# A change to a kernel

A Trainium2 kernel in Tile for eight cores. Each change is traced through the code before it is run; then its result is given, and at the end why.

## The inputs

From the reference program:

~~~python
D_MODEL = 1024
BATCH = 1
SEQ = 1024
DEPTH = 2
GRID_W = 64
CTX_LEN = 256
N_EVEN = (DEPTH + 1) // 2
N_ODD = DEPTH // 2
EPS = 1e-6
ML_HEADS = 4
ML_DK = 64
ML_DV = 128
ML_CHUNK = 64
SC_WIDTH = D_MODEL // 2
CONV_K = 3
HYB_SIZES = (ML_HEADS * ML_DK, ML_HEADS * ML_DK, ML_HEADS * ML_DV, ML_HEADS * ML_DV, 4 * ML_HEADS, SC_WIDTH, SC_WIDTH, SC_WIDTH)
HYB_IN = sum(HYB_SIZES)
HYB_OUT = ML_HEADS * ML_DV + SC_WIDTH
ATT_HEADS = 16
KV_HEADS = 4
HEAD_DIM = 64
ATT_IN = (ATT_HEADS + 2 * KV_HEADS) * HEAD_DIM
Q_BLOCK = 128
ROPE_THETA = 10000.0
MLP_HIDDEN = 4 * D_MODEL
kernel_name = "hybrid_mlstm_conv_gqa_dit_trunk"
_drawn_inputs = setup_float32
def setup_float32(seed: int = 0) -> dict:
    key = jax.random.key(0)
    ks = jax.random.split(key, 20)
    nrm = lambda k, shape, s: jax.random.normal(k, shape, jnp.float32) * s
    d = D_MODEL
    ig_b = nrm(ks[11], (N_EVEN, 2, ML_HEADS), 0.1)
    fg_b = jnp.linspace(3.0, 6.0, ML_HEADS, dtype=jnp.float32)[None, None, :] + nrm(ks[12], (N_EVEN, 2, ML_HEADS), 0.1)
    return {
        "x": nrm(ks[0], (BATCH, SEQ, d), 1.0),
        "c": nrm(ks[1], (BATCH, d), 1.0),
        "ctx": nrm(ks[2], (BATCH, CTX_LEN, d), 1.0),
        "c_ctx": nrm(ks[3], (d,), 1.0),
        "ada_w": nrm(ks[4], (DEPTH, d, 6 * d), d ** -0.5),
        "ada_b": nrm(ks[5], (DEPTH, 6 * d), 0.02),
        "norm1_g": 1.0 + nrm(ks[6], (DEPTH, d), 0.05),
        "norm2_g": 1.0 + nrm(ks[7], (DEPTH, d), 0.05),
        "mlp_w1": nrm(ks[8], (DEPTH, d, MLP_HIDDEN), d ** -0.5),
        "mlp_w2": nrm(ks[9], (DEPTH, MLP_HIDDEN, d), MLP_HIDDEN ** -0.5),
        "hyb_w_in": nrm(ks[10], (N_EVEN, d, HYB_IN), d ** -0.5),
        "hyb_gate_b": jnp.stack([ig_b, fg_b], axis=2).reshape(N_EVEN, 4 * ML_HEADS),
        "mlstm_norm_g": 1.0 + nrm(ks[13], (N_EVEN, ML_HEADS * ML_DV), 0.05),
        "conv_w": nrm(ks[14], (N_EVEN, CONV_K, SC_WIDTH), CONV_K ** -0.5),
        "hyb_w_out": nrm(ks[15], (N_EVEN, HYB_OUT, d), HYB_OUT ** -0.5),
        "att_w_in": nrm(ks[16], (N_ODD, d, ATT_IN), d ** -0.5),
        "q_norm_g": 1.0 + nrm(ks[17], (N_ODD, HEAD_DIM), 0.05),
        "k_norm_g": 1.0 + nrm(ks[18], (N_ODD, HEAD_DIM), 0.05),
        "att_w_out": nrm(ks[19], (N_ODD, ATT_HEADS * HEAD_DIM, d), (ATT_HEADS * HEAD_DIM) ** -0.5),
    }
def setup_float32(seed=0):
    import zlib
    import numpy as np
    out = dict(_drawn_inputs(seed))
    spreads = {}
    factors = {'mlstm_norm_g': 6.503, 'q_norm_g': 8.0, 'k_norm_g': 8.0}
    for name, (base, spread) in spreads.items():
        noise = np.random.default_rng([zlib.crc32(name.encode()), seed]).standard_normal(out[name].shape)
        drawn = base * np.exp(spread * noise) if base else spread * noise
        out[name] = __import__('jax').numpy.asarray(drawn.astype(out[name].dtype))
    for name, factor in factors.items():
        out[name] = (out[name] * factor).astype(out[name].dtype)
    return out
def setup_inputs():
    return {k: jnp.asarray(v).astype(jnp.bfloat16) for k, v in setup_float32(0).items()}
~~~

## The kernel

This version passes the check below. Parts that the changes do not touch are left out, as marked.

~~~python
import numpy as np
import concourse.bass as bass
import concourse.tile as tile
from concourse import mybir
F32 = mybir.dt.float32
BF = mybir.dt.bfloat16
FP = mybir.dt.float16
AF = mybir.ActivationFunctionType
ALU = mybir.AluOpType
AX = mybir.AxisListType
AXES = ("core_a", "core_b", "hbm")
GROUPS = [list(range(8))]
EPS = 1e-6
NT = 10
BIG = 1e30
def input_shard_spec():
    return {
        "ada_w": (None, AXES, None),
        "c": (None, AXES),
        "c_ctx": (AXES,),
    }
def _row(d, n):
    return n if d == 0 else 32 + (n - 2 if n >= 2 else n + 8)
def _back(j):
    return (1, 0)[j] if j < 2 else 11 - j
# ... lines 26 to 53 left out
def kernel(tc, ins, outs):
# ... lines 55 to 57 left out
    t_flags = nc.inline_tensor(flags, name="t_flags")
    t_rope = nc.inline_tensor(rope, name="t_rope")
    nc.scalar.preload_act_table_set("natural_log_exp_and_others")
    from contextlib import ExitStack
    with ExitStack() as es:
        es.enter_context(nc.allow_non_contiguous_dma(reason="small strided loads"))
        es.enter_context(nc.allow_low_precision(reason="fp16 activations"))
        pool = es.enter_context(tc.tile_pool(name="pool", bufs=1))
        rsd = es.enter_context(tc.tile_pool(name="rsd", bufs=2))
        ring = es.enter_context(tc.tile_pool(name="ring", bufs=8))
        PS = bass.MemoryType.PSUM
        esp = es.enter_context(ExitStack())
        psp = esp.enter_context(tc.tile_pool(name="psp", bufs=3, space=PS))
        psf = esp.enter_context(tc.tile_pool(name="psf", bufs=2, space=PS))
        pacc = esp.enter_context(tc.tile_pool(name="pacc", bufs=1, space=PS))
        es0 = es.enter_context(ExitStack())
        p0 = es0.enter_context(tc.tile_pool(name="p0", bufs=1))
        def ps(shape, dt=F32):
            return psp.tile(shape, dt, tag="ps", name="ps")
        def pf(shape, dt=F32):
            return psf.tile(shape, dt, tag="pf", name="pf")
        V, S, G, T = nc.vector, nc.scalar, nc.gpsimd, nc.tensor
        pid_sp = nc.sync.partition_id()
        pid_g = nc.gpsimd.partition_id()
# ... lines 82 to 85 left out
        X0, C0 = ins["x"][0], ins["ctx"][0]
        HW = ins["hyb_w_in"][0].rearrange("(k p) c -> p k c", p=128)
        ownx = p0.tile([128, 1024], BF, name="ownx")
        nc.sync.dma_start(out=ownx[:], in_=X0[bass.ds(pid_sp * 128, 128), :])
        aux = p0.tile([32, 1024], BF, name="aux")
        nc.scalar.dma_start(out=aux[:], in_=C0[bass.ds(pid_s * 32, 32), :])
        csil = p0.tile([128, 2], BF, name="csil")
        G.dma_start(out=csil[:, 0:1], in_=ins["c"][0, :].unsqueeze(1))
        G.dma_start(out=csil[:, 1:2], in_=ins["c_ctx"][:].unsqueeze(1))
        adaw = ring.tile([128, 2048], BF, tag="w", name="adaw0")
        nc.sync.dma_start(out=adaw[:], in_=ins["ada_w"][0, :, 0:2048])
        packt = pool.tile([128, 508], F32, name="packt")
        nc.sync.dma_start(out=packt[:], in_=t_pack[:, :])
        prm = p0.tile([128, 128], BF, name="prm")
        G.dma_start(out=prm[0:16, :], in_=ins["norm1_g"].rearrange("l (k p) -> (l k) p", p=128))
        G.dma_start(out=prm[16:32, :], in_=ins["norm2_g"].rearrange("l (k p) -> (l k) p", p=128))
        G.dma_start(out=prm[32:128, :], in_=ins["ada_b"].rearrange("l (k p) -> (l k) p", p=128))
        wqk = p0.tile([128, 8, 128], BF, name="wqk")
        wnat = p0.tile([128, 8, 68], BF, name="wnat")
        w16 = p0.tile([128, 8, 16], BF, name="w16")
# ... lines 106 to 110 left out
        idf = packt[:, 0:128]
        trif, trib = packt[0:42, 128:170], packt[0:42, 170:212]
        idh = pool.tile([128, 128], FP, name="idh")
        idb = pool.tile([128, 128], BF, name="idb")
        V.tensor_copy(idh[:], idf)
        G.tensor_copy(idb[:], idf)
        onesb = pool.tile([128, 128], BF, name="onesb")
        G.memset(onesb[:], 1.0)
        ones1 = p0.tile([1, 128], F32, name="ones1")
        G.memset(ones1[:], 1.0)
        onesf = pool.tile([128, 128], F32, name="onesf")
        V.memset(onesf[:], 1.0)
        epsv = pool.tile([128, 2], F32, name="epsv")
        V.memset(epsv[:, 0:1], EPS)
        V.memset(epsv[:, 1:2], 1.0)
        eps_c, one_c = epsv[:, 0:1], epsv[:, 1:2]
        def rstd(out, in_, n):
            p = in_.shape[0]
            S.activation(out, in_, AF.Ln, scale=1.0 / n, bias=eps_c[0:p, :])
            S.activation(out, out, AF.Exp, scale=-0.5)
        modv = pool.tile([128, 2, 48, 2], F32, name="modv")
        cols = pool.tile([128, 128], F32, name="cols")
        as0 = p0.tile([128, 32], F32, name="as0")
        ar0 = p0.tile([128, 8, 32], F32, name="ar0")
        sndx = p0.tile([128, 8, 128], FP, name="sndx")
        sndc = p0.tile([128, 8, 32], FP, name="sndc")
        hall = p0.tile([128, 8, 8, 128], FP, name="hall")
        hcx = p0.tile([128, 8, 8, 32], FP, tag="t1", name="hcx")
        def ada_mm(pa, parts):
            o = 0
            for (l, t0, n, w, c0) in parts:
                for i in range(n):
                    T.matmul(pa[:, o:o + 2], w[:, c0 + i * 128:c0 + (i + 1) * 128], sc[:], start=(o == 0), stop=True, skip_group_check=True)
                    o += 2
        def ada_sum(rcv, tot, parts, tag):
            red = p0.tile([128, tot], F32, name="ad" + tag)
            V.tensor_reduce(red[:], rcv[:].rearrange("p r c -> p c r"), AX.X, ALU.add)
            o = 0
            for (l, t0, n, w, c0) in parts:
                V.tensor_tensor(
                    modv[:, l, t0:t0 + n, :],
                    red[:, o:o + 2 * n].rearrange("p (t w) -> p t w", w=2),
                    cols[:, 32 + l * 48 + t0:32 + l * 48 + t0 + n].unsqueeze(2).to_broadcast([128, n, 2]),
                    ALU.add)
                o += 2 * n
        with tc.collective(replica_groups=GROUPS, shared_outs=[ar0[:], hcx[:], hall[:]], sems=3) as cc:
            junk = p0.tile([128, 1024], BF, name="junk")
            junk2 = p0.tile([128, 512], BF, name="junk2")
            ssp = p0.tile([128, 2, 2], F32, name="ssp")
# ... lines 160 to 164 left out
            ss = p0.tile([128, 2], F32, name="ss")
            V.tensor_tensor(ss[:], ssp[:, :, 0], ssp[:, :, 1], ALU.add)
            rs = p0.tile([128, 2], F32, name="rs")
            rstd(rs[:], ss[:], 1024)
            dgx = p0.tile([128, 128], FP, name="dgx")
            dgc = p0.tile([32, 32], FP, name="dgc")
            V.tensor_scalar(dgx[:], idh[:], rs[:, 0:1], None, ALU.mult)
            V.tensor_scalar(dgc[:], idh[0:32, 0:32], rs[0:32, 1:2], None, ALU.mult)
            for k0 in range(0, 8, 3):
                kk = list(range(k0, min(8, k0 + 3)))
                m = len(kk)
                po = ps([128, 3, 160])
                for i, k in enumerate(kk):
                    ksl = slice(k * 128, (k + 1) * 128)
                    T.matmul(po[:, i, 0:128], ownx[:, ksl], dgx[:], start=True, stop=True)
                    T.matmul(po[:, i, 128:160], aux[:, ksl], dgc[:], start=True, stop=True)
                if k0 == 3:
                    V.tensor_copy(sndx[:, k0:k0 + m, :], po[:, 0:m, 0:128])
                else:
                    S.activation(sndx[:, k0:k0 + m, :], po[:, 0:m, 0:128], AF.Copy)
                tail_snd = V.tensor_copy(sndc[:, k0:k0 + m, :], po[:, 0:m, 128:160])
            ce = p0.tile([128, 2], F32, name="ce")
            S.activation(ce[:], csil[:], AF.Exp, scale=-1.0)
            G.tensor_scalar(ce[:], ce[:], 1.0, None, ALU.add)
            V.reciprocal(ce[:], ce[:])
            sc = p0.tile([128, 2], FP, name="sc")
            V.tensor_tensor(sc[:], ce[:], csil[:], ALU.mult)
            part0 = [(0, 0, 16, adaw, 0)]
            pa = pf([128, 32])
            ada_mm(pa, part0)
            V.tensor_copy(as0[:], pa[:])
# ... lines 196 to 202 left out
        def pace(d, on, why):
            tc.add_manual_dep(d.ins, on.ins.name, mybir.DependencyInfo(mybir.DependencyClass.Sync, mybir.DependencyReason.DATA), reason=why)
        def wload(src, shape):
            t = ring.tile(shape, BF, tag="w", name="w")
            d = nc.sync.dma_start(out=t[:], in_=src)
            if len(paced) >= 2:
                pace(d, paced[-2], "pace")
            else:
                pace(d, tail_snd, "pace")
            paced.append(d)
            return t
        halo = p0.tile([4, 1024], BF, name="halo")
        G.dma_start(out=halo[0:1, :], in_=X0[bass.ds((pid_g * 128 + 1023) % 1024, 1), :])
        G.dma_start(out=halo[1:2, :], in_=X0[bass.ds((pid_g * 128 + 128) % 1024, 1), :])
        G.dma_start(out=halo[2:3, :], in_=C0[bass.ds((pid_g * 32 + 255) % 256, 1), :])
        G.dma_start(out=halo[3:4, :], in_=C0[bass.ds((pid_g * 32 + 32) % 256, 1), :])
        gb16 = p0.tile([1, 16], BF, name="gb16")
        G.dma_start(out=gb16[:], in_=ins["hyb_gate_b"][0:1, :])
        prm2 = p0.tile([16, 128], BF, name="prm2")
        G.dma_start(out=prm2[0:4, :], in_=ins["mlstm_norm_g"].rearrange("l (k p) -> (l k) p", p=128))
        G.dma_start(out=prm2[4:16, :], in_=ins["conv_w"][0].rearrange("t (k p) -> (t k) p", p=128))
        flg = p0.tile([128, 2], F32, name="flg")
        G.dma_start(out=flg[:], in_=t_flags[bass.ds(pid_g, 1), :, :].squeeze(0))
        ropet = pool.tile([128, 2, 64], FP, name="ropet")
        G.dma_start(out=ropet[:], in_=t_rope[bass.ds(pid_g * 128, 128), :, :])
        qkg = pool.tile([128, 2, 64], BF, name="qkg")
        G.dma_start(out=qkg[:, 0, :], in_=ins["q_norm_g"][0:1, :].partition_broadcast(128))
        G.dma_start(out=qkg[:, 1, :], in_=ins["k_norm_g"][0:1, :].partition_broadcast(128))
# ... lines 231 to 234 left out
        gb4 = p0.tile([1, 4], F32, name="gb4")
        G.tensor_copy(gb4[:], gb16[:, bass.ds(hd_g, 4, 4)])
        def scale_cols(l, m, g0, name):
            st = pool.tile([128, 8, 2], F32, name=name)
            V.scalar_tensor_tensor(
                st[:], modv[:, l, m * 8:(m + 1) * 8, :], 1.0,
                cols[:, g0:g0 + 8].unsqueeze(2).to_broadcast([128, 8, 2]), ALU.add, ALU.mult)
            return st
        ada_sum(ar0, 32, part0, "0")
        s1 = scale_cols(0, 1, 0, "s1")
        sh16 = p0.tile([128, 8, 2], FP, name="sh16")
        V.tensor_copy(sh16[:], modv[:, 0, 0:8, :])
        wns, wqs = [None] * 2, [None] * 2
        for w in (1, 0):
            eng = V if w == 0 else G
            wns[w] = p0.tile([128, 8, 68], FP, name=f"wns{w}")
            eng.tensor_tensor(wns[w][:], wnat[:], s1[:, :, w:w + 1].to_broadcast([128, 8, 68]), ALU.mult)
            wqs[w] = p0.tile([128, 8, 128], FP, name=f"wqs{w}")
# ... lines 253 to 258 left out
        bn = p0.tile([128, 2, 68], F32, name="bn")
# ... lines 260 to 263 left out
        brow = p0.tile([2, 128], FP, name="brow")
        V.tensor_copy(brow[:], pbq[:])
        hc = p0.tile([128, 8, 256], FP, name="hc")
        V.tensor_copy(hc[:].rearrange("p k (r t) -> p k r t", t=32), hcx[:].rearrange("p r k t -> p k r t"))
        vaug = p0.tile([128, NT, 65], FP, name="vaug")
        G.memset(vaug[:, :, 64:65], 1.0)
        gat = p0.tile([128, 2, 64], F32, name="gat")
# ... lines 271 to 283 left out
        qT = p0.tile([128, 1280], FP, name="qT")
        kT = p0.tile([64, 1280], FP, name="kT")
        for (c0, n) in ((0, 256), (256, 512), (768, 512)):
            w = 1 if c0 == 0 else 0
            pq = ps([128, n])
            for k in range(8):
                if w:
                    rhs = hc[:, k, :]
                else:
                    t0 = (c0 - 256) // 128
                    rhs = hall[:, t0:t0 + 4, k, :]
                T.matmul(pq[:], wqs[w][:, k, :], rhs, start=(k == 0), stop=False)
            T.matmul(pq[:], brow[:], idh[0:2, w:w + 1].to_broadcast([2, n]), start=False, stop=True)
            V.tensor_copy(kT[:, c0:c0 + n], pq[64:128, :])
            S.activation(qT[0:64, c0:c0 + n], pq[0:64, :], AF.Copy, scale=0.125)
            S.activation(qT[64:128, c0:c0 + n], pq[0:64, :], AF.Copy, scale=0.125)
        def sm(shape, name, dt=F32):
            return p0.tile(shape, dt, name=name)
        R = 42
        DIRS = ((0, 1), (32, -1))
# ... lines 304 to 318 left out
        hnz = p0.tile([128, 2, NT, 128], FP, name="hnz")
# ... lines 320 to 364 left out
        MB = sm([128, 128], "MB")
# ... lines 366 to 385 left out
        kw = p0.tile([128, 2, NT, 64], FP, name="kw")
# ... lines 387 to 393 left out
        Call = p0.tile([128, NT, 65], F32, name="Call")
        C16 = p0.tile([128, NT, 2, 65], FP, name="C16")
        G.memset(C16[:], 0.0)
        pU = [pacc.tile([128, 7, 65], F32, tag=f"acc{b}", name="pU") for b in range(2)]
# ... lines 398 to 408 left out
        Dm = p0.tile([128, 2, NT, 128], FP, tag="t1", name="Dm")
        PT = p0.tile([128, 2, NT, 128], FP, name="PT")
        qa = p0.tile([128, 1280], FP, name="qa")
        send = p0.tile([128, 8, 160], FP, name="send")
        dn = p0.tile([128, 2, NT, 2], F32, name="dn")
# ... lines 414 to 456 left out
        hO = p0.tile([128, 8, 164], FP, name="hO")
        xT = rsd.tile([128, 8, 160], F32, tag="rs", name="xT")
# ... lines 459 to 465 left out
        ssh = p0.tile([4, 1], F32, name="ssh")
        S.activation(junk[0:4, :], halo[:], AF.Square, accum_out=ssh[:])
        rstd(ssh[:], ssh[:], 1024)
        dgh = p0.tile([4, 4], FP, name="dgh")
# ... lines 470 to 473 left out
        hl = p0.tile([128, 8, 4], F32, name="hl")
# ... lines 475 to 478 left out
        for k0 in range(0, 8, 3):
# ... lines 480 to 486 left out
        cols2 = pool.tile([128, 16], F32, name="cols2")
# ... lines 488 to 490 left out
        p0b = p0
# ... lines 492 to 495 left out
        HO = ins["hyb_w_out"][0].rearrange("(k p) c -> p k c", p=128)
        Wout = [None, None]
        Wout[1] = wload(HO[:, 4:8, :], [128, 4, 1024])
# ... lines 499 to 501 left out
        Wout[0] = wload(HO[:, 0:4, :], [128, 4, 1024])
        part1 = [(0, 16, 32, a0, 0), (1, 0, 32, a1, 0), (1, 32, 16, a2, 0)]
        as1 = p0.tile([128, 160], F32, name="as1")
        ar1 = p0.tile([128, 8, 160], F32, name="ar1")
        recv = p0.tile([128, 8, 160], FP, name="recv")
# ... lines 507 to 515 left out
        og = p0b.tile([128, 4, 160], F32, name="og")
        cT = p0b.tile([128, 4, 160], FP, name="cT")
        gcs = p0b.tile([128, 4, 164], F32, name="gcs")
        zp = p0b.tile([128, 4, 164], F32, name="zp")
        gbs = p0b.tile([128, 4, 160], F32, name="gbs")
        def ownproj(W, ct, pslice, lo, hi):
            for k in range(8):
                T.matmul(pslice, W[:, k, ct * 128:(ct + 1) * 128], hO[:, k, lo:hi], start=(k == 0), stop=(k == 7))
        for half in range(2):
# ... lines 525 to 541 left out
            V.tensor_scalar(og[:, cs_, 0:128], po_[:, :, 1:129], -1.0, 40.0, ALU.mult, ALU.min)
            V.tensor_scalar(og[:, cs_, 128:160], po_[:, :, 131:163], -1.0, 40.0, ALU.mult, ALU.min)
        for (cix, f) in ((0, 0), (129, 1), (130, 0), (163, 1)):
            V.tensor_scalar(zp[:, :, cix:cix + 1], zp[:, :, cix:cix + 1], flg[:, f:f + 1], None, ALU.mult)
        cv = p0b.tile([128, 4, 162], F32, name="cv")
        for ct in range(4):
            w = lambda k: cols2[:, 4 + k * 4 + ct:5 + k * 4 + ct]
            V.tensor_scalar(cv[:, ct, :], zp[:, ct, 0:162], w(0), None, ALU.mult)
            V.scalar_tensor_tensor(cv[:, ct, :], zp[:, ct, 1:163], w(1), cv[:, ct, :], ALU.mult, ALU.add)
            V.scalar_tensor_tensor(cv[:, ct, :], zp[:, ct, 2:164], w(2), cv[:, ct, :], ALU.mult, ALU.add)
        V.tensor_tensor(cT[:, :, 0:128], cv[:, :, 0:128], gbs[:, :, 0:128], ALU.mult)
        V.tensor_tensor(cT[:, :, 128:160], cv[:, :, 130:162], gbs[:, :, 128:160], ALU.mult)
        S.activation(og[:], og[:], AF.Exp)
        S.activation(og[:], og[:], AF.Ln, bias=one_c)
        S.activation(og[:], og[:], AF.Exp, scale=-1.0)
        for h in range(4):
            V.tensor_scalar(og[:, h, :], og[:, h, :], cols2[:, h:h + 1], None, ALU.mult)
        def accs():
            return [pacc.tile([128, 3, 160], F32, tag=f"acc{b}", name=f"acc{b}") for b in range(3)]
        def region(ac, d, n):
            return ac[d // 3][:, d % 3, 0:n]
        ac = accs()
        for kk in range(4):
# ... lines 565 to 567 left out
        hs = p0b.tile([128, 4, 160], F32, name="hs")
        rv = recv[:].rearrange("p (h d) t -> p h d t", d=2)
        V.tensor_tensor(hs[:], rv[:, :, 0, :], rv[:, :, 1, :], ALU.add)
        hsq = p0b.tile([128, 4, 160], BF, name="hsq")
        S.activation(hsq[:], hs[:], AF.Square)
        hr = p0b.tile([128, 4, 160], F32, name="hr")
        for i in range(2):
            pv = ps([128, 2, 160])
            T.matmul(pv[:], onesb[:], hsq[:, 2 * i:2 * i + 2, :], start=True, stop=True)
            S.activation(hr[:, 2 * i:2 * i + 2, :], pv[:], AF.Ln, scale=1.0 / 128, bias=eps_c)
        S.activation(hr[:], hr[:], AF.Exp, scale=-0.5)
        V.tensor_tensor(og[:], og[:], hr[:], ALU.mult)
        mT = p0b.tile([128, 4, 160], FP, name="mT")
        V.tensor_tensor(mT[:], og[:], hs[:], ALU.mult)
        def res_d(r, l, m, d, n, src, dst):
            V.scalar_tensor_tensor(dst[:, d, 0:128], r[:, 0:128], modv[:, l, m * 8 + d, 0:1], src[:, d, 0:128], ALU.mult, ALU.add)
            if n > 128:
                V.scalar_tensor_tensor(dst[:, d, 128:160], r[:, 128:160], modv[:, l, m * 8 + d, 1:2], src[:, d, 128:160], ALU.mult, ALU.add)
        class Norm:
            def __init__(self, src, n, l, m_sh, g0, m_sc, name):
                self.src, self.n, self.l, self.m_sh, self.name = src, n, l, m_sh, name
                self.s = scale_cols(l, m_sc, g0, "sc" + name)
                self.sq = wk.tile([128, 8, n], BF, tag="nsq", bufs=1, name="nsq")
                self.pv = ps([128, n])
            def square(self, d):
                S.activation(self.sq[:, d, :], self.src[:, d, 0:self.n], AF.Square)
            def add(self, d):
                T.matmul(self.pv[:], onesb[:], self.sq[:, d, :], start=(d == 0), stop=(d == 7))
            def finish(self):
                n, l, src, s = self.n, self.l, self.src, self.s
                rb = wk.tile([128, n], F32, tag="nrb", bufs=1, name="nrb")
                rstd(rb[:], self.pv[:], 1024)
                h = rsd.tile([128, 8, n], FP, tag="h", name="h" + self.name)
                tm = wk.tile([128, 8, n], F32, tag="ntm", bufs=1, name="ntm")
                for k in range(8):
                    sh = modv[:, l, self.m_sh * 8 + k, :]
                    (G if k in (3, 6) else V).tensor_tensor(tm[:, k, :], src[:, k, 0:n], rb[:], ALU.mult)
                    if k in (2, 5, 7):
                        V.tensor_scalar(h[:, k, 0:128], tm[:, k, 0:128], s[:, k, 0:1], sh[:, 0:1], ALU.mult, ALU.add)
                    else:
                        S.activation(h[:, k, 0:128], tm[:, k, 0:128], AF.Identity, scale=s[:, k, 0:1], bias=sh[:, 0:1])
                    if n > 128:
                        G.tensor_scalar(h[:, k, 128:n], tm[:, k, 128:n], s[:, k, 1:2], sh[:, 1:2], ALU.mult, ALU.add)
                return h
        es0.close()
        wk = es.enter_context(tc.tile_pool(name="wk", bufs=3, reuse_waits="tile"))
        p1 = es.enter_context(tc.tile_pool(name="p1", bufs=1, reuse_waits="tile"))
        x1 = rsd.tile([128, 8, 160], F32, tag="rs", name="x1")
        for d in range(8):
            for kk in range(4):
# ... lines 618 to 621 left out
        for d in range(8):
            nm.square(d)
            nm.add(d)
        h2 = nm.finish()
        def mlp_hidden(l, h, n, c, mid):
            W1 = ins["mlp_w1"][l].rearrange("(k p) c -> p k c", p=128)
            w1 = wload(W1[:, :, c * 512:(c + 1) * 512], [128, 8, 512])
            for hh in range(2):
                pm_ = ps([128, 2, n])
                for i in range(2):
                    t = hh * 2 + i
                    for k in range(8):
                        T.matmul(pm_[:, i, :], w1[:, k, t * 128:(t + 1) * 128], h[:, k, :], start=(k == 0), stop=(k == 7))
                rl = wk.tile([128, 2, n], F32, tag="rl", name="rl")
                S.activation(rl[:], pm_[:], AF.Relu)
                V.tensor_tensor(mid[:, 2 * hh:2 * hh + 2, :], rl[:], rl[:], ALU.mult)
        mids = p1.tile([128, 8, 4, 160], BF, tag="mids", name="mids0")
# ... lines 639 to 642 left out
        x2 = rsd.tile([128, 8, 160], F32, tag="rs", name="x2")
# ... lines 644 to 657 left out
        AW = ins["att_w_in"][0].rearrange("(k p) c -> p k c", p=128)
        Wkv = wload(AW[:, :, 1024:1536], [128, 8, 512])
        Wq = [wload(AW[:, :, i * 512:(i + 1) * 512], [128, 8, 512]) for i in range(2)]
        gq = p1.tile([128, 2, 64], FP, name="gqt")
        V.tensor_scalar(gq[:, 0, :], qkg[:, 0, :], 0.125, None, ALU.mult)
        V.tensor_copy(gq[:, 1, :], qkg[:, 1, :])
        rt = p1.tile([128, 2, 2, 64], FP, name="rt")
# ... lines 665 to 671 left out
        def headnorm(src, p, nh, out):
            s3 = src.rearrange("p (h d) -> p h d", d=64)
            hq = wk.tile([128, 8, 64], F32, tag="hq", bufs=2, name="hq")
            S.activation(hq[0:p, 0:nh, :], s3, AF.Square)
            st = wk.tile([128, 8], F32, tag="hst", bufs=2, name="hst")
            V.tensor_reduce(st[0:p, 0:nh], hq[0:p, 0:nh, :], AX.X, ALU.add)
            rstd(st[0:p, 0:nh], st[0:p, 0:nh], 64)
            V.tensor_tensor(out[:], s3, st[0:p, 0:nh].unsqueeze(2).to_broadcast([p, nh, 64]), ALU.mult)
        def rope_(o, nh, gi, name):
            out = p1.tile([128, nh, 64], FP, name="rp" + name)
            tb = wk.tile([128, 8, 64], FP, tag="rpt", bufs=2, name="rpt")
# ... lines 683 to 692 left out
        kall = p1.tile([128, 8, 4, 160], FP, name="kall")
        G.memset(kall[64:128, :, :, :], 1.0)
        vall = p1.tile([128, 8, 324], FP, name="vall")
        qaug = p1.tile([128, 16, 128], FP, name="qaug")
        G.memset(qaug[64:128, :, :], 0.0)
        ksnd = p1.tile([64, 4, 160], FP, name="ksnd")
        vsnd = p1.tile([128, 324], FP, name="vsnd")
        G.memset(vsnd[:, 0:260].rearrange("p (h d) -> p h d", d=65)[:, :, 64:65], 1.0)
        vt = p1.tile([128, 2, 4, 65], FP, name="vt")
        G.memset(vt[:, :, :, 64:65], 1.0)
        with tc.collective(replica_groups=GROUPS, shared_outs=[kall[0:64, :, :, :], vall[:]], sems=2) as cc:
# ... lines 704 to 710 left out
            kn = p1.tile([128, 4, 64], FP, name="kn")
            headnorm(pkv[:, 0:256], 128, 4, kn)
            kr = rope_(kn, 4, 1, "k")
            kcn = p1.tile([32, 4, 64], FP, name="kcn")
            kcg = p1.tile([32, 4, 64], FP, name="kcg")
# ... lines 716 to 729 left out
            vcn = p1.tile([32, 256], FP, name="vcn")
# ... lines 731 to 738 left out
        qn = p1.tile([128, 2, 8, 64], FP, name="qn")
# ... lines 740 to 753 left out
        gN = p1.tile([128, 1024], F32, name="gN")
        for i in range(2):
            p_ = pf([128, 4, 128])
            for k in range(4):
                dg = wk.tile([128, 128], F32, tag="dg", name="dg")
# ... lines 759 to 761 left out
        kc = p1.tile([128, 4, 256], FP, name="kc")
        vc = p1.tile([128, 2, 256], FP, name="vc")
# ... lines 764 to 773 left out
        pE = es.enter_context(tc.tile_pool(name="pE", bufs=2, space=PS, reuse_waits="tile"))
        pOp = es.enter_context(tc.tile_pool(name="pOp", bufs=1, space=PS, reuse_waits="tile"))
        esq = es.enter_context(ExitStack())
        pS = esq.enter_context(tc.tile_pool(name="pS", bufs=2, space=PS, reuse_waits="tile"))
        pC = esq.enter_context(tc.tile_pool(name="pC", bufs=1, space=PS, reuse_waits="tile"))
        mx = p1.tile([128, 16, 2], F32, name="mx")
        nmx = p1.tile([128, 16], FP, name="nmx")
        oN = p1.tile([128, 16, 64], FP, name="oN")
        oT = p1.tile([128, 8, 128], FP, name="oT")
        def s_unit(h):
            g = h // 4
            p_ = pS.tile([128, 2, 512], F32, tag="pS", name="pS")
            for i in range(2):
                T.matmul(p_[:, i, :], qaug[:, h, :], kall[:, 4 * i:4 * i + 4, g, 0:128], start=True, stop=True)
            V.tensor_reduce(mx[:, h, 0:1], p_[:], AX.XY, ALU.max)
        def c_unit(h0):
            g = h0 // 4
            pc = pC.tile([128, 2, 256], F32, tag="pC", name="pC")
            for i in range(2):
                T.matmul(pc[:, i, :], qaug[:, h0 + i, :], kall[:, :, g, 128:160], start=True, stop=True)
            V.tensor_reduce(mx[:, h0:h0 + 2, 1], pc[:], AX.X, ALU.max)
        def n_unit(g):
            V.tensor_reduce(nmx[:, 4 * g:4 * g + 4], mx[:, 4 * g:4 * g + 4, :], AX.X, ALU.max, negate=True)
            pr_ = pE.tile([128, 512], F32, tag="pE", name="pr_")
            for i in range(4):
                T.matmul(pr_[64:65, i * 128:(i + 1) * 128], nmx[:, 4 * g + i:4 * g + i + 1], idh[:], start=True, stop=True)
            S.activation(qaug[64:65, 4 * g:4 * g + 4, :].rearrange("p a b -> p (a b)"), pr_[64:65, :], AF.Copy)
        def units(g):
            h = 4 * g
            return [lambda: s_unit(h), lambda: s_unit(h + 1), lambda: c_unit(h), lambda: s_unit(h + 2),
                    lambda: s_unit(h + 3), lambda: c_unit(h + 2), lambda: n_unit(g)]
        pts, pOs = {}, {}
        def e_step(i):
            g, t = divmod(i, 10)
            kl = kall[:, t, g, 0:128] if t < 8 else kc[:, g, (t - 8) * 128:(t - 7) * 128]
            p_ = pE.tile([128, 512], F32, tag="pE", name="pE")
            T.matmul(p_[:], kl, qaug[:, 4 * g:4 * g + 4, :].rearrange("p a b -> p (a b)"), start=True, stop=True)
            pt = wk.tile([128, 4, 128], FP, tag="pt", bufs=5, name="pt")
            S.activation(pt[:].rearrange("p a b -> p (a b)"), p_[:], AF.Exp)
            pts[i] = pt
        def v_step(i):
            g, t = divmod(i, 10)
            vl = vall[:, t, g * 65:g * 65 + 65] if t < 8 else vt[:, t - 8, g, :]
            if t == 0:
                pOs[g] = pOp.tile([128, 4, 65], F32, tag="pO", name="pO")
            pO, pt = pOs[g], pts.pop(i)
            for j in range(4):
                T.matmul(pO[:, j, :], pt[:, j, :], vl, start=(t == 0 and j == 0), stop=(t == 9), skip_group_check=True)
            if t == 9:
                rl_ = wk.tile([128, 4], F32, tag="rcl", name="rcl")
                V.reciprocal(rl_[:], pO[:, :, 64])
                V.tensor_tensor(oN[:, 4 * g:4 * g + 4, :], pO[:, :, 0:64], rl_[:].unsqueeze(2).to_broadcast([128, 4, 64]), ALU.mult)
# ... lines 826 to 831 left out
        LOOK = 2
        AO = ins["att_w_out"][0].rearrange("(k p) c -> p k c", p=128)
        Wao = [wload(AO[:, 4 * i:4 * i + 4, :], [128, 4, 1024]) for i in range(2)]
        oNf = oN[:].rearrange("p h d -> p (h d)")
        def o_t(g):
            p_ = pf([128, 2, 128])
            for k in range(2):
                kq = 2 * g + k
                T.matmul(p_[:, k, :], oNf[:, kq * 128:(kq + 1) * 128], idh[:], start=True, stop=True)
            V.tensor_copy(oT[:, 2 * g:2 * g + 2, :], p_[:])
        def w_o(kq, d):
            T.matmul(region(ac, d, 128), Wao[kq // 4][:, kq % 4, d * 128:(d + 1) * 128], oT[:, kq, :],
                     start=(kq == 0 and d % 3 == 0), stop=(kq == 7), skip_group_check=True)
        for i in range(LOOK):
            e_step(i)
        for i in range(40):
# ... lines 848 to 852 left out
            if i == 29:
                esq.close()
                psf = es.enter_context(tc.tile_pool(name="psf2", bufs=2, space=PS, reuse_waits="tile"))
                pacc = es.enter_context(tc.tile_pool(name="pacc2", bufs=1, space=PS, reuse_waits="tile"))
# ... lines 857 to 864 left out
        def ps(shape, dt=F32):
            return pE.tile(shape, dt, tag="pE", name="ps")
        x3 = rsd.tile([128, 8, 160], F32, tag="rs", name="x3")
# ... lines 868 to 876 left out
        xN = p1.tile([128, 1024], F32, name="xN")
        mids = p1.tile([128, 8, 4, 128], BF, tag="mids", name="mids1")
        osb = p1.tile([128, 4, 256], BF, name="osb")
        ft = p1.tile([128, 4, 256], F32, name="ft")
        oall = p1.tile([128, 4, 8, 256], BF, name="oall")
# ... lines 882 to 907 left out
~~~

## The check

Each version is built for the chip and then run in the instruction-level simulator with its race detector on. The run must end, and the outputs must be finite and agree with the reference within bounds. A version can fail by a data race, a semaphore race, a deadlock, NaN or inf, wrong values, a read of memory that it has not written, or a refusal by the build. The simulator fills memory that was never written with NaN and refuses most reads of bytes that still belong to an earlier tile. Tile gives a tile its slot at its first write; tiles of one tag take their slots in the order in which the code first writes them, while other ready work may be reordered; a deadlock over slots is found when the kernel is built. The race detector takes semaphore waits and drains, with what follows from them, as order. Queue order serves between TensorE's matmuls and transposes, except in the row-tile case below; on another engine it does not order a compute instruction's write after an earlier compute instruction's read, whatever the distance. It also counts as data races, when nothing orders them, two engines on one PSUM bank and 32-partition quadrant, reads included; two matmuls from different row tiles of one tiling mode into one bank and quadrant; and two Pool instructions in which different Q7 cores both read or both write the same 16 partitions, the cores being counted from each operand's start partition. A wait on an engine's compute instruction covers its earlier compute instructions. Most reads of SBUF or PSUM bytes last written under another tensor's name are refused, padding included.

## Change 1, to the kernel above

~~~diff
--- before.py
+++ after.py
@@ -108,6 +108,23 @@
         nc.sync.dma_start(out=w16[:], in_=HW[:, :, 1536:1552])
         nc.sync.dma_start(out=wqk[:, :, 0:64], in_=HW[:, :, bass.ds(hd_sp * 64, 64)])
         nc.sync.dma_start(out=wqk[:, :, 64:128], in_=HW[:, :, bass.ds(hd_sp * 64 + 256, 64)])
+        halo = p0.tile([4, 1024], BF, name="halo")
+        nc.sync.dma_start(out=halo[0:1, :], in_=X0[bass.ds((pid_sp * 128 + 1023) % 1024, 1), :])
+        nc.sync.dma_start(out=halo[1:2, :], in_=X0[bass.ds((pid_sp * 128 + 128) % 1024, 1), :])
+        nc.sync.dma_start(out=halo[2:3, :], in_=C0[bass.ds((pid_sp * 32 + 255) % 256, 1), :])
+        nc.sync.dma_start(out=halo[3:4, :], in_=C0[bass.ds((pid_sp * 32 + 32) % 256, 1), :])
+        gb16 = p0.tile([1, 16], BF, name="gb16")
+        nc.sync.dma_start(out=gb16[:], in_=ins["hyb_gate_b"][0:1, :])
+        prm2 = p0.tile([16, 128], BF, name="prm2")
+        nc.sync.dma_start(out=prm2[0:4, :], in_=ins["mlstm_norm_g"].rearrange("l (k p) -> (l k) p", p=128))
+        nc.sync.dma_start(out=prm2[4:16, :], in_=ins["conv_w"][0].rearrange("t (k p) -> (t k) p", p=128))
+        flg = p0.tile([128, 2], F32, name="flg")
+        nc.sync.dma_start(out=flg[:], in_=t_flags[bass.ds(pid_sp, 1), :, :].squeeze(0))
+        ropet = pool.tile([128, 2, 64], FP, name="ropet")
+        nc.sync.dma_start(out=ropet[:], in_=t_rope[bass.ds(pid_sp * 128, 128), :, :])
+        qkg = pool.tile([128, 2, 64], BF, name="qkg")
+        nc.sync.dma_start(out=qkg[:, 0, :], in_=ins["q_norm_g"][0:1, :].partition_broadcast(128))
+        nc.sync.dma_start(out=qkg[:, 1, :], in_=ins["k_norm_g"][0:1, :].partition_broadcast(128))
         idf = packt[:, 0:128]
         trif, trib = packt[0:42, 128:170], packt[0:42, 170:212]
         idh = pool.tile([128, 128], FP, name="idh")
@@ -120,10 +137,11 @@
         G.memset(ones1[:], 1.0)
         onesf = pool.tile([128, 128], F32, name="onesf")
         V.memset(onesf[:], 1.0)
-        epsv = pool.tile([128, 2], F32, name="epsv")
+        epsv = pool.tile([128, 3], F32, name="epsv")
+        V.memset(epsv[:, 2:3], 40.0)
         V.memset(epsv[:, 0:1], EPS)
         V.memset(epsv[:, 1:2], 1.0)
-        eps_c, one_c = epsv[:, 0:1], epsv[:, 1:2]
+        eps_c, one_c, b40 = epsv[:, 0:1], epsv[:, 1:2], epsv[:, 2:3]
         def rstd(out, in_, n):
             p = in_.shape[0]
             S.activation(out, in_, AF.Ln, scale=1.0 / n, bias=eps_c[0:p, :])
@@ -144,7 +162,7 @@
                     o += 2
         def ada_sum(rcv, tot, parts, tag):
             red = p0.tile([128, tot], F32, name="ad" + tag)
-            V.tensor_reduce(red[:], rcv[:].rearrange("p r c -> p c r"), AX.X, ALU.add)
+            first = V.tensor_reduce(red[:], rcv[:].rearrange("p r c -> p c r"), AX.X, ALU.add)
             o = 0
             for (l, t0, n, w, c0) in parts:
                 V.tensor_tensor(
@@ -153,7 +171,18 @@
                     cols[:, 32 + l * 48 + t0:32 + l * 48 + t0 + n].unsqueeze(2).to_broadcast([128, n, 2]),
                     ALU.add)
                 o += 2 * n
+            return first
         with tc.collective(replica_groups=GROUPS, shared_outs=[ar0[:], hcx[:], hall[:]], sems=3) as cc:
+            ce = p0.tile([128, 2], F32, name="ce")
+            S.activation(ce[:], csil[:], AF.Exp, scale=-1.0)
+            V.tensor_scalar(ce[:], ce[:], 1.0, None, ALU.add)
+            V.reciprocal(ce[:], ce[:])
+            sc = p0.tile([128, 2], FP, name="sc")
+            V.tensor_tensor(sc[:], ce[:], csil[:], ALU.mult)
+            part0 = [(0, 0, 16, adaw, 0)]
+            pa = pf([128, 32])
+            ada_mm(pa, part0)
+            V.tensor_copy(as0[:], pa[:])
             junk = p0.tile([128, 1024], BF, name="junk")
             junk2 = p0.tile([128, 512], BF, name="junk2")
             ssp = p0.tile([128, 2, 2], F32, name="ssp")
@@ -170,29 +199,15 @@
             dgc = p0.tile([32, 32], FP, name="dgc")
             V.tensor_scalar(dgx[:], idh[:], rs[:, 0:1], None, ALU.mult)
             V.tensor_scalar(dgc[:], idh[0:32, 0:32], rs[0:32, 1:2], None, ALU.mult)
-            for k0 in range(0, 8, 3):
-                kk = list(range(k0, min(8, k0 + 3)))
-                m = len(kk)
-                po = ps([128, 3, 160])
-                for i, k in enumerate(kk):
-                    ksl = slice(k * 128, (k + 1) * 128)
-                    T.matmul(po[:, i, 0:128], ownx[:, ksl], dgx[:], start=True, stop=True)
-                    T.matmul(po[:, i, 128:160], aux[:, ksl], dgc[:], start=True, stop=True)
-                if k0 == 3:
-                    V.tensor_copy(sndx[:, k0:k0 + m, :], po[:, 0:m, 0:128])
-                else:
-                    S.activation(sndx[:, k0:k0 + m, :], po[:, 0:m, 0:128], AF.Copy)
-                tail_snd = V.tensor_copy(sndc[:, k0:k0 + m, :], po[:, 0:m, 128:160])
-            ce = p0.tile([128, 2], F32, name="ce")
-            S.activation(ce[:], csil[:], AF.Exp, scale=-1.0)
-            G.tensor_scalar(ce[:], ce[:], 1.0, None, ALU.add)
-            V.reciprocal(ce[:], ce[:])
-            sc = p0.tile([128, 2], FP, name="sc")
-            V.tensor_tensor(sc[:], ce[:], csil[:], ALU.mult)
-            part0 = [(0, 0, 16, adaw, 0)]
-            pa = pf([128, 32])
-            ada_mm(pa, part0)
-            V.tensor_copy(as0[:], pa[:])
+            pox = [ps([128, 4, 128]) for _ in range(2)]
+            for k in range(8):
+                T.matmul(pox[k // 4][:, k % 4, :], ownx[:, k * 128:(k + 1) * 128], dgx[:], start=True, stop=True)
+            poc = ps([128, 8, 32])
+            for k in range(8):
+                T.matmul(poc[:, k, :], aux[:, k * 128:(k + 1) * 128], dgc[:], start=True, stop=True)
+            S.activation(sndx[:, 0:4, :], pox[0][:], AF.Copy)
+            V.tensor_copy(sndx[:, 4:8, :], pox[1][:])
+            S.activation(sndc[:], poc[:], AF.Copy)
             cc.remote_dma_broadcast_einops(ar0[:], as0[:], remote_sem=cc.sems[0], repeat="R p f -> S p R f")
             cc.remote_dma_broadcast_einops(hcx[:].rearrange("p r k t -> p r (k t)"), sndc[:].rearrange("p k t -> p (k t)"), remote_sem=cc.sems[1], repeat="R p f -> S p R f")
             cc.remote_dma_broadcast_einops(hall[:].rearrange("p r k t -> p r (k t)"), sndx[:].rearrange("p k t -> p (k t)"), remote_sem=cc.sems[2], repeat="R p f -> S p R f")
@@ -208,26 +223,9 @@
             if len(paced) >= 2:
                 pace(d, paced[-2], "pace")
             else:
-                pace(d, tail_snd, "pace")
+                pace(d, ada_in, "pace")
             paced.append(d)
             return t
-        halo = p0.tile([4, 1024], BF, name="halo")
-        G.dma_start(out=halo[0:1, :], in_=X0[bass.ds((pid_g * 128 + 1023) % 1024, 1), :])
-        G.dma_start(out=halo[1:2, :], in_=X0[bass.ds((pid_g * 128 + 128) % 1024, 1), :])
-        G.dma_start(out=halo[2:3, :], in_=C0[bass.ds((pid_g * 32 + 255) % 256, 1), :])
-        G.dma_start(out=halo[3:4, :], in_=C0[bass.ds((pid_g * 32 + 32) % 256, 1), :])
-        gb16 = p0.tile([1, 16], BF, name="gb16")
-        G.dma_start(out=gb16[:], in_=ins["hyb_gate_b"][0:1, :])
-        prm2 = p0.tile([16, 128], BF, name="prm2")
-        G.dma_start(out=prm2[0:4, :], in_=ins["mlstm_norm_g"].rearrange("l (k p) -> (l k) p", p=128))
-        G.dma_start(out=prm2[4:16, :], in_=ins["conv_w"][0].rearrange("t (k p) -> (t k) p", p=128))
-        flg = p0.tile([128, 2], F32, name="flg")
-        G.dma_start(out=flg[:], in_=t_flags[bass.ds(pid_g, 1), :, :].squeeze(0))
-        ropet = pool.tile([128, 2, 64], FP, name="ropet")
-        G.dma_start(out=ropet[:], in_=t_rope[bass.ds(pid_g * 128, 128), :, :])
-        qkg = pool.tile([128, 2, 64], BF, name="qkg")
-        G.dma_start(out=qkg[:, 0, :], in_=ins["q_norm_g"][0:1, :].partition_broadcast(128))
-        G.dma_start(out=qkg[:, 1, :], in_=ins["k_norm_g"][0:1, :].partition_broadcast(128))
         pcol = pf([128, 128])
         T.matmul(pcol[:], prm[:], idb[:], start=True, stop=True)
         V.tensor_copy(cols[:], pcol[:])
@@ -240,7 +238,7 @@
                 st[:], modv[:, l, m * 8:(m + 1) * 8, :], 1.0,
                 cols[:, g0:g0 + 8].unsqueeze(2).to_broadcast([128, 8, 2]), ALU.add, ALU.mult)
             return st
-        ada_sum(ar0, 32, part0, "0")
+        ada_in = ada_sum(ar0, 32, part0, "0")
         s1 = scale_cols(0, 1, 0, "s1")
         sh16 = p0.tile([128, 8, 2], FP, name="sh16")
         V.tensor_copy(sh16[:], modv[:, 0, 0:8, :])
@@ -248,7 +246,7 @@
         for w in (1, 0):
             eng = V if w == 0 else G
             wns[w] = p0.tile([128, 8, 68], FP, name=f"wns{w}")
-            eng.tensor_tensor(wns[w][:], wnat[:], s1[:, :, w:w + 1].to_broadcast([128, 8, 68]), ALU.mult)
+            V.tensor_tensor(wns[w][:], wnat[:], s1[:, :, w:w + 1].to_broadcast([128, 8, 68]), ALU.mult)
             wqs[w] = p0.tile([128, 8, 128], FP, name=f"wqs{w}")
             eng.tensor_tensor(wqs[w][:], wqk[:], s1[:, :, w:w + 1].to_broadcast([128, 8, 128]), ALU.mult)
         pbn = pf([128, 2, 68])
@@ -281,22 +279,6 @@
                 V.tensor_tensor(gat[:, :, r0:r0 + m], pn[:, :, 64 + 2 * d:66 + 2 * d].rearrange("p n c -> p c n"),
                                 bn[:, w, 64 + 2 * d:66 + 2 * d].unsqueeze(2).to_broadcast([128, 2, m]), ALU.add)
             V.tensor_tensor(vaug[:, a:b, 0:64], pn[:, :, 0:64], bn[:, w, 0:64].unsqueeze(1).to_broadcast([128, m, 64]), ALU.add)
-        qT = p0.tile([128, 1280], FP, name="qT")
-        kT = p0.tile([64, 1280], FP, name="kT")
-        for (c0, n) in ((0, 256), (256, 512), (768, 512)):
-            w = 1 if c0 == 0 else 0
-            pq = ps([128, n])
-            for k in range(8):
-                if w:
-                    rhs = hc[:, k, :]
-                else:
-                    t0 = (c0 - 256) // 128
-                    rhs = hall[:, t0:t0 + 4, k, :]
-                T.matmul(pq[:], wqs[w][:, k, :], rhs, start=(k == 0), stop=False)
-            T.matmul(pq[:], brow[:], idh[0:2, w:w + 1].to_broadcast([2, n]), start=False, stop=True)
-            V.tensor_copy(kT[:, c0:c0 + n], pq[64:128, :])
-            S.activation(qT[0:64, c0:c0 + n], pq[0:64, :], AF.Copy, scale=0.125)
-            S.activation(qT[64:128, c0:c0 + n], pq[0:64, :], AF.Copy, scale=0.125)
         def sm(shape, name, dt=F32):
             return p0.tile(shape, dt, name=name)
         R = 42
@@ -383,6 +365,22 @@
         T.matmul(pad[64:128, :], ones1[:, 0:64], dd[:, 32:42][:, ::-1], start=True, stop=True)
         adec = sm([128, 10], "adec")
         S.activation(adec[:], pad[:], AF.Exp)
+        qT = p0.tile([128, 1280], FP, name="qT")
+        kT = p0.tile([64, 1280], FP, name="kT")
+        for (c0, n) in ((256, 512), (768, 512), (0, 256)):
+            w = 1 if c0 == 0 else 0
+            pq = ps([128, n])
+            for k in range(8):
+                if w:
+                    rhs = hc[:, k, :]
+                else:
+                    t0 = (c0 - 256) // 128
+                    rhs = hall[:, t0:t0 + 4, k, :]
+                T.matmul(pq[:], wqs[w][:, k, :], rhs, start=(k == 0), stop=False)
+            T.matmul(pq[:], brow[:], idh[0:2, w:w + 1].to_broadcast([2, n]), start=False, stop=True)
+            V.tensor_copy(kT[:, c0:c0 + n], pq[64:128, :])
+            S.activation(qT[0:64, c0:c0 + n], pq[0:64, :], AF.Copy, scale=0.125)
+            S.activation(qT[64:128, c0:c0 + n], pq[0:64, :], AF.Copy, scale=0.125)
         kw = p0.tile([128, 2, NT, 64], FP, name="kw")
         for (a, b) in ((0, 2), (2, 10)):
             pk_ = ps([128, b - a, 64])
@@ -539,23 +537,24 @@
             po_ = pf([128, 2, 164])
             for i in range(2):
                 ownproj(Wo, half * 2 + i, po_[:, i, :], 0, 164)
-            V.tensor_scalar(og[:, cs_, 0:128], po_[:, :, 1:129], -1.0, 40.0, ALU.mult, ALU.min)
-            V.tensor_scalar(og[:, cs_, 128:160], po_[:, :, 131:163], -1.0, 40.0, ALU.mult, ALU.min)
+            S.activation(og[:, cs_, 0:128], po_[:, :, 1:129], AF.Relu, bias=b40)
+            S.activation(og[:, cs_, 128:160], po_[:, :, 131:163], AF.Relu, bias=b40)
         for (cix, f) in ((0, 0), (129, 1), (130, 0), (163, 1)):
-            V.tensor_scalar(zp[:, :, cix:cix + 1], zp[:, :, cix:cix + 1], flg[:, f:f + 1], None, ALU.mult)
+            G.tensor_scalar(zp[:, :, cix:cix + 1], zp[:, :, cix:cix + 1], flg[:, f:f + 1], None, ALU.mult)
         cv = p0b.tile([128, 4, 162], F32, name="cv")
         for ct in range(4):
             w = lambda k: cols2[:, 4 + k * 4 + ct:5 + k * 4 + ct]
-            V.tensor_scalar(cv[:, ct, :], zp[:, ct, 0:162], w(0), None, ALU.mult)
-            V.scalar_tensor_tensor(cv[:, ct, :], zp[:, ct, 1:163], w(1), cv[:, ct, :], ALU.mult, ALU.add)
-            V.scalar_tensor_tensor(cv[:, ct, :], zp[:, ct, 2:164], w(2), cv[:, ct, :], ALU.mult, ALU.add)
+            E_ = V if ct == 3 else G
+            E_.tensor_scalar(cv[:, ct, :], zp[:, ct, 0:162], w(0), None, ALU.mult)
+            E_.scalar_tensor_tensor(cv[:, ct, :], zp[:, ct, 1:163], w(1), cv[:, ct, :], ALU.mult, ALU.add)
+            E_.scalar_tensor_tensor(cv[:, ct, :], zp[:, ct, 2:164], w(2), cv[:, ct, :], ALU.mult, ALU.add)
         V.tensor_tensor(cT[:, :, 0:128], cv[:, :, 0:128], gbs[:, :, 0:128], ALU.mult)
         V.tensor_tensor(cT[:, :, 128:160], cv[:, :, 130:162], gbs[:, :, 128:160], ALU.mult)
-        S.activation(og[:], og[:], AF.Exp)
+        S.activation(og[:], og[:], AF.Exp, scale=-1.0, bias=b40)
         S.activation(og[:], og[:], AF.Ln, bias=one_c)
         S.activation(og[:], og[:], AF.Exp, scale=-1.0)
         for h in range(4):
-            V.tensor_scalar(og[:, h, :], og[:, h, :], cols2[:, h:h + 1], None, ALU.mult)
+            G.tensor_scalar(og[:, h, :], og[:, h, :], cols2[:, h:h + 1], None, ALU.mult)
         def accs():
             return [pacc.tile([128, 3, 160], F32, tag=f"acc{b}", name=f"acc{b}") for b in range(3)]
         def region(ac, d, n):
@@ -567,18 +566,19 @@
                          start=(kk == 0 and d % 3 == 0), stop=False, skip_group_check=True)
         hs = p0b.tile([128, 4, 160], F32, name="hs")
         rv = recv[:].rearrange("p (h d) t -> p h d t", d=2)
-        V.tensor_tensor(hs[:], rv[:, :, 0, :], rv[:, :, 1, :], ALU.add)
         hsq = p0b.tile([128, 4, 160], BF, name="hsq")
-        S.activation(hsq[:], hs[:], AF.Square)
         hr = p0b.tile([128, 4, 160], F32, name="hr")
+        mT = p0b.tile([128, 4, 160], FP, name="mT")
         for i in range(2):
+            h2_ = slice(2 * i, 2 * i + 2)
+            V.tensor_tensor(hs[:, h2_, :], rv[:, h2_, 0, :], rv[:, h2_, 1, :], ALU.add)
+            S.activation(hsq[:, h2_, :], hs[:, h2_, :], AF.Square)
+            V.tensor_tensor(og[:, h2_, :], og[:, h2_, :], hs[:, h2_, :], ALU.mult)
             pv = ps([128, 2, 160])
-            T.matmul(pv[:], onesb[:], hsq[:, 2 * i:2 * i + 2, :], start=True, stop=True)
-            S.activation(hr[:, 2 * i:2 * i + 2, :], pv[:], AF.Ln, scale=1.0 / 128, bias=eps_c)
-        S.activation(hr[:], hr[:], AF.Exp, scale=-0.5)
-        V.tensor_tensor(og[:], og[:], hr[:], ALU.mult)
-        mT = p0b.tile([128, 4, 160], FP, name="mT")
-        V.tensor_tensor(mT[:], og[:], hs[:], ALU.mult)
+            T.matmul(pv[:], onesb[:], hsq[:, h2_, :], start=True, stop=True)
+            S.activation(hr[:, h2_, :], pv[:], AF.Ln, scale=1.0 / 128, bias=eps_c)
+            S.activation(hr[:, h2_, :], hr[:, h2_, :], AF.Exp, scale=-0.5)
+            V.tensor_tensor(mT[:, h2_, :], og[:, h2_, :], hr[:, h2_, :], ALU.mult)
         def res_d(r, l, m, d, n, src, dst):
             V.scalar_tensor_tensor(dst[:, d, 0:128], r[:, 0:128], modv[:, l, m * 8 + d, 0:1], src[:, d, 0:128], ALU.mult, ALU.add)
             if n > 128:
@@ -599,28 +599,37 @@
                 rstd(rb[:], self.pv[:], 1024)
                 h = rsd.tile([128, 8, n], FP, tag="h", name="h" + self.name)
                 tm = wk.tile([128, 8, n], F32, tag="ntm", bufs=1, name="ntm")
-                for k in range(8):
-                    sh = modv[:, l, self.m_sh * 8 + k, :]
-                    (G if k in (3, 6) else V).tensor_tensor(tm[:, k, :], src[:, k, 0:n], rb[:], ALU.mult)
-                    if k in (2, 5, 7):
-                        V.tensor_scalar(h[:, k, 0:128], tm[:, k, 0:128], s[:, k, 0:1], sh[:, 0:1], ALU.mult, ALU.add)
-                    else:
-                        S.activation(h[:, k, 0:128], tm[:, k, 0:128], AF.Identity, scale=s[:, k, 0:1], bias=sh[:, 0:1])
+                m0 = self.m_sh * 8
+                for k0 in (0, 4):
+                    V.tensor_tensor(tm[:, k0:k0 + 4, :], src[:, k0:k0 + 4, 0:n], rb[:].unsqueeze(1).to_broadcast([128, 4, n]), ALU.mult)
+                    for k in range(k0, k0 + 4):
+                        sh = modv[:, l, m0 + k, :]
+                        if k in (1, 3, 6):
+                            V.tensor_scalar(h[:, k, 0:128], tm[:, k, 0:128], s[:, k, 0:1], sh[:, 0:1], ALU.mult, ALU.add)
+                        else:
+                            S.activation(h[:, k, 0:128], tm[:, k, 0:128], AF.Identity, scale=s[:, k, 0:1], bias=sh[:, 0:1])
                     if n > 128:
-                        G.tensor_scalar(h[:, k, 128:n], tm[:, k, 128:n], s[:, k, 1:2], sh[:, 1:2], ALU.mult, ALU.add)
+                        kk_ = slice(k0, k0 + 4)
+                        E_ = G if k0 == 0 else V
+                        E_.tensor_tensor(tm[:, kk_, 128:n], tm[:, kk_, 128:n], s[:, kk_, 1:2].to_broadcast([128, 4, n - 128]), ALU.mult)
+                        E_.tensor_tensor(h[:, kk_, 128:n], tm[:, kk_, 128:n], modv[:, l, m0 + k0:m0 + k0 + 4, 1:2].to_broadcast([128, 4, n - 128]), ALU.add)
                 return h
         es0.close()
         wk = es.enter_context(tc.tile_pool(name="wk", bufs=3, reuse_waits="tile"))
         p1 = es.enter_context(tc.tile_pool(name="p1", bufs=1, reuse_waits="tile"))
         x1 = rsd.tile([128, 8, 160], F32, tag="rs", name="x1")
+        for kk in range(2):
+            for d in range(8):
+                T.matmul(region(ac, d, 160), Wout[0][:, kk, d * 128:(d + 1) * 128], mT[:, kk, :], start=False, stop=False, skip_group_check=True)
         for d in range(8):
-            for kk in range(4):
+            for kk in range(2, 4):
                 T.matmul(region(ac, d, 160), Wout[0][:, kk, d * 128:(d + 1) * 128], mT[:, kk, :],
                          start=False, stop=(kk == 3), skip_group_check=True)
             res_d(region(ac, d, 160), 0, 2, d, 160, xT, x1)
         nm = Norm(x1, 160, 0, 3, 16, 4, "n2")
         for d in range(8):
             nm.square(d)
+        for d in range(8):
             nm.add(d)
         h2 = nm.finish()
         def mlp_hidden(l, h, n, c, mid):
~~~

### Trace

1. Hunks in order.
   - Loads of `halo`, `gb16`, `prm2`, `flg`, `ropet`, `qkg` move from the `G` queue to `nc.sync`, with `pid_sp` for `pid_g`.
   - `epsv` grows to three columns; `b40` is column 2.
   - `ada_sum` returns its reduce.
   - The `ce`/`sc`/`pa`/`as0` chain moves to the front of the first collective; its add of 1.0 goes to `V`.
   - The send products use two `pox` banks and one `poc` bank of tag `ps`.
   - `wload` paces on `ada_in` instead of `tail_snd`.
   - Both `wns` are made on `V`.
   - The `qT`/`kT` loop moves below `adec`, in another order.
   - The gate clamp becomes Relu with bias 40; `zp`, most of `cv` and the `og` scaling go to `G`.
   - `hs` to `mT` run in halves.
   - `Norm.finish` uses blocks of four; the `Wout[0]` matmuls run kk 0-1 for all d first; the squares precede the adds.

2. Moved loads. Can HWDGE carry them? The Trainium skill's DMA page gives cast and accumulate during DMA to GpSimd only. `halo`, `gb16`, `prm2` and `qkg` are BF and their inputs are bfloat16, so no cast occurs. `flg` is F32 and `ropet` is FP; their sources `t_flags` and `t_rope` come from tables whose dtype is in left-out lines, so that point rests on unseen code. A float32 `rope` would make `nc.sync.dma_start(out=ropet[:], ...)` a cast and be refused. Nothing printed shows such a mismatch.

3. Offsets of the moved loads. For core 0, `(0*128+1023) % 1024` is 1023 and the next row is 128; for core 7 they are (896+1023)%1024 = 895 and (896+128)%1024 = 0. Context rows for core 7 are (224+255)%256 = 223 and 0. These are the old rows. `pid_sp` is the sync engine's own value, already used by the `ownx` load. Each load precedes every reader: `gb4` copies `gb16`, `ssh` squares `halo`, and the `zp` masks read `flg`.

4. `epsv`. `V.memset(epsv[:, 2:3], 40.0)` writes column 2, and `b40` is that column under the same tile name. The other two columns are still written. `rstd` slices only `eps_c`.

5. First collective, modulation chain. `csil` arrives by `G.dma_start`, `ce` gets exp(-c), plus 1, reciprocal, times c: SiLU as before. `ada_mm` writes `pa[:, o:o+2]` with start only at o=0; the start clears the bank's bits over all four quadrants, since M=128, and the other 15 matmuls touch disjoint columns and overwrite. `as0` is written before the broadcast that reads it. `adaw` is loaded earlier. Closed.

6. Send products. `pox` is 4*128*4 = 2048 bytes, one full bank; `poc` is 8*32*4 = 1024 bytes. Three tiles against `bufs=3` in `psp`: no slot is needed twice. k=0 writes `pox[0][:,0]`, k=5 writes `pox[1][:,1]`, k=7 writes `pox[1][:,3]`. Does a later `start=True` in a bank spoil an earlier product? It clears bits, not data, and every product is a single matmul. K=128 and K=32 products used to share a bank and now do not. `S` reads `pox[0]` and `poc`, `V` reads `pox[1]`: different banks. The copies cover `sndx[:, 0:8]` and all of `sndc`, so the broadcasts read written bytes.

7. Pacing. Is `ada_in` bound before the first `wload`? The printed calls begin at `Wout[1] = wload(...)`, far below `ada_in = ada_sum(ar0, 32, part0, "0")`; of the stretch between the definition and that call only a line is hidden. `first` is an engine instruction as `tail_snd` was, so `on.ins.name` exists. Could it cycle? `ada_in` waits for `ar0`, which needs `as0`, `adaw` and the peers' sends; none of them uses a `wload` tile. Later loads wait on `paced[-2]`. A sync queue stalled at the first weight load holds back only weight loads, because the loads that `ada_in` needs are coded earlier. Any hidden use of `tail_snd` is not visible.

8. `wns`. `wnat` and the broadcast `s1` start at partition 0, so no quadrant difference arises on `V`. `wqs[1]` remains on `G` as printed.

9. `qT`/`kT` move. Inputs `hc`, `hall`, `wqs`, `brow`, `idh` are all written above and have their own slots; `hcx`, which shares `t1` with `Dm`, is read by the `hc` copy and not here. For c0=256, t0=0 and `hall[:, 0:4]`; for 768, t0=4 and `hall[:, 4:8]`; for 0, `hc`, w=1. All 1280 columns are written. A reader between old and new place would raise a name error at the build; the lines up to `adec` are partly hidden, but the visible ones build gates, and `kw` and `qa` come after. Each `pq` is at most 2048 bytes and is released by its three copies, none of which needs a later `ps` tile.

10. Loop variables left behind by that block: w now ends 1, not 0. The next printed uses rebind it (`w = lambda`, loop heads), so nothing printed reads the stale value.

11. Gate arithmetic. The old value is exp(min(-x,40)). Now r = relu(x+40) and exp(40-r). For x=2: r=42, exp(-2). For x=-50: r=0, exp(40). Same function; rounding near 40 is about 4e-6 absolute. Relu from PSUM with a `[128,1]` bias is an ordinary ACTIVATE, and the skill's ScalarE page puts relu in every table set. `og` is fully written: `cs_` halves, 0:128 and 128:160.

12. `G` work. `zp`, `cv`, `og`, `cols2`, `flg` are SBUF tiles starting at partition 0, so PSUM is never an operand of Pool and core k always meets its own 16 partitions: the cross-core pattern that the GPSIMD page warns of is absent. `G` writes `cv[:, 0:3]`, `V` writes `cv[:, 3]`, and `cT` on `V` reads all of it after Tile's waits. The in-place steps read and write one address pattern, and each follows its predecessor through tracked tiles. Is `scalar_tensor_tensor` legal on Pool? The Trainium skill does not say; what it forbids there is PSUM, and this form has none.

13. Halved norm. i=0 covers heads 0-1, i=1 heads 2-3. `mT` = gate*hs*hr, the same product in another order. `hsq` halves are written before the `pv` matmul reads them, and `pv` is 1280 bytes.

14. Output matmuls. Contributions kk=0,1 for d=0..7 and then kk=2,3 accumulate with `start=False` into banks whose bits the earlier `ac` loop set; no start intervenes, so each sum is complete when `res_d` reads it. `res_d` for d=0 shares a bank with d=1's matmuls, which Tile keeps apart by bank. `mT` and `Wout` are read after `es0.close()`, as already printed; the new pools carry `reuse_waits="tile"`. The first `wk` writer, `nsq`, needs `x1`, and no matmul on `mT` waits for it, so no cycle forms.

15. `Norm.finish`. For k0=4, n=160: `tm[:, 4:8, :]` = src times `rb`; heads use columns 0:128, while the tail step alters only 128:160 in place. `s[:, 4:8, 1:2]` and `modv[:, l, m0+4:m0+8, 1:2]` broadcast to [128,4,32]. k0=0 is on `G`, k0=4 on `V`, disjoint k. With n=128 the tail is skipped. All of `h` is written. The square loop fills all of `nsq`, then eight adds run with start at d=0 and stop at d=7.

16. Weighing. No printed line yields a race, a cycle, an unwritten read or a changed value. What remains is possible rather than certain: a dtype cast on the `ropet` load, or a refusal of the Pool `scalar_tensor_tensor`. The riskiest new access is the first weight load's wait on `ada_in`, closed by `ada_in = ada_sum(ar0, 32, part0, "0")` standing above every printed call. The forecast is a pass.

Verdict before the run: it passes the check (chance of passing: 80 in 100).

### Result

The version was refused by the build.

~~~text
ValueError: I-1122: Engine Pool is invalid for TensorScalarPtr instruction. Must be DVE. A scalar_tensor_tensor runs only on the Vector engine (DVE), and the compiler refuses the program. Use nc.vector.scalar_tensor_tensor
~~~

## Trying a fix

The message refuses a `scalar_tensor_tensor` on Pool: the build names it TensorScalarPtr and accepts it only on the Vector engine. The change set `E_ = V if ct == 3 else G` and issued all three taps through `E_`. For `ct` 0, 1 and 2 that puts taps `w(1)` and `w(2)` on `G`, six refused instructions; steps 12 and 16 raised the question but let them pass. The first tap is a plain `tensor_scalar` with a pointer scalar, a form that the passing version already ran on `G` in `Norm.finish`. The other printed `scalar_tensor_tensor` calls, in `scale_cols` and `res_d`, are on `V`. A repair can put the two fused taps on `V`; leaving the first tap on `E_` keeps that part of the move to Pool and needs no scratch tile.

~~~diff
--- before.py
+++ after.py
@@ -547,6 +547,6 @@
             E_ = V if ct == 3 else G
             E_.tensor_scalar(cv[:, ct, :], zp[:, ct, 0:162], w(0), None, ALU.mult)
-            E_.scalar_tensor_tensor(cv[:, ct, :], zp[:, ct, 1:163], w(1), cv[:, ct, :], ALU.mult, ALU.add)
-            E_.scalar_tensor_tensor(cv[:, ct, :], zp[:, ct, 2:164], w(2), cv[:, ct, :], ALU.mult, ALU.add)
+            V.scalar_tensor_tensor(cv[:, ct, :], zp[:, ct, 1:163], w(1), cv[:, ct, :], ALU.mult, ALU.add)
+            V.scalar_tensor_tensor(cv[:, ct, :], zp[:, ct, 2:164], w(2), cv[:, ct, :], ALU.mult, ALU.add)
         V.tensor_tensor(cT[:, :, 0:128], cv[:, :, 0:128], gbs[:, :, 0:128], ALU.mult)
         V.tensor_tensor(cT[:, :, 128:160], cv[:, :, 130:162], gbs[:, :, 128:160], ALU.mult)
~~~

No printed `scalar_tensor_tensor` then remains on `G`. `V` reads `cv[:, ct, :]` after `G` wrote the first tap, an ordinary tracked dependency in SBUF with the same arithmetic and no new tile. The refusal came at the build, so it may hide a later fault: the wait on `ada_in`, the halved norm, or the four-row tail in `Norm.finish`. The trace found none in these, and a pass is likelier than not. Chance of passing: 80 in 100.

The patched version passed the check.

The run confirms that the two fused taps were what the build refused and that nothing printed behind them fails the check; it was not run on a chip. The patch cures the fault. It gives up Pool's share of those taps and keeps the first tap there for `ct` 0 to 2. `G.tensor_scalar` and `G.tensor_tensor` with a scratch tile might be another mend, which no run tried. No run tested the other hunks alone.

## Why change 1 failed

The rule that decides the case is the one in the message: `scalar_tensor_tensor` belongs to the Vector engine alone. The refusal turns on the engine and the opcode; values, shapes and memory play no part. In the original kernel all three steps for every `ct` ran on `V`, and that choice of engine protected the two fused ones.

On a chip. The build refuses this version, so no program exists and nothing reaches a chip.

The trace in hindsight. Step 12 went wrong. It reached the right question, "Is `scalar_tensor_tensor` legal on Pool?", and then answered: "what it forbids there is PSUM, and this form has none." Legal memory was taken for a legal opcode. The printed code gave a warning: every `scalar_tensor_tensor` in the printed part of the passing kernel is written on `V`, in `scale_cols`, in the `cv` taps and in `res_d`. `G` is there given `tensor_scalar`, copies, memsets and, through `eng` and in `Norm.finish`, `tensor_tensor`, so the fused form had no printed precedent on that engine.

Step 16 named that refusal as merely possible and still forecast a pass.

Its other worry, the cast in the `ropet` load from step 2, did not come true: the patched version keeps that load on `nc.sync` and passes. The recounts in steps 3, 6, 9, 11 and 13 hold.

To carry over. When a change moves work from Vector to Pool, check each opcode for legality on Pool separately from its operands' memory. `scalar_tensor_tensor` is Vector only, whereas `tensor_scalar` with a per-partition scalar was accepted on Pool here.
